# Stick-breaking attention: depth of the transposed-weight ring, gather batching and the lags of the gather and output copies

A Trainium2 kernel in raw Bass, reviewed for correctness before it was run.

## The reference

~~~python
import math
import jax, jax.numpy as jnp
from jax import lax
import numpy as np
D_MODEL = 1024
BATCH = 1
SEQ = 2048
DEPTH = 1
SSM_WIDTH = D_MODEL // 2
SSM_GROUP = 16
SSM_GROUPS = SSM_WIDTH // SSM_GROUP
SSM_STATE = 64
SB_HEAD_DIM = 64
SB_WIDTH = D_MODEL // 2
SB_HEADS = SB_WIDTH // SB_HEAD_DIM
MIX_WIDTH = SSM_WIDTH + SB_WIDTH
IN_WIDTH = SSM_WIDTH + 3 * SB_WIDTH
Q_BLOCK = 128
MEM_LEN = 256
XA_HEADS = 4
XA_HEAD_DIM = 128
XA_WIDTH = XA_HEADS * XA_HEAD_DIM
D_FF = 4 * D_MODEL
NORM_EPS = 1e-6
DT_MIN = 1e-3
DT_MAX = 1e-1
kernel_name = "hymba_s5_stickbreaking_block"
def rmsnorm(x, g):
    xf = x.astype(jnp.float32)
    xf = xf * lax.rsqrt(jnp.mean(xf * xf, axis=-1, keepdims=True) + NORM_EPS)
    return (xf * g.astype(jnp.float32)).astype(x.dtype)
def _linear_recurrence_combine(left, right):
    a_l, b_l = left
    a_r, b_r = right
    return a_r * a_l, a_r * b_l + b_r
def s5_mixer(u, a_re, a_im, log_dt, b_re, b_im, c_re, c_im, d_skip, w_glu):
    bsz, seq, _ = u.shape
    f32 = jnp.float32
    uf = u.astype(f32).reshape(bsz, seq, SSM_GROUPS, SSM_GROUP)
    lam = lax.complex(a_re.astype(f32), a_im.astype(f32))
    dt = jnp.exp(log_dt.astype(f32))[:, None]
    a_bar = jnp.exp(lam * dt)
    b = lax.complex(b_re.astype(f32), b_im.astype(f32))
    b_bar = ((a_bar - 1.0) / lam)[..., None] * b
    c = lax.complex(c_re.astype(f32), c_im.astype(f32))
    bu = jnp.einsum('bsgc,gpc->bsgp', uf.astype(jnp.complex64), b_bar)
    a_seq = jnp.broadcast_to(a_bar[None, None], (1, seq, SSM_GROUPS, SSM_STATE))
    _, states = lax.associative_scan(_linear_recurrence_combine, (a_seq, bu), axis=1)
    y = jnp.einsum('bsgp,gcp->bsgc', states, c).real + d_skip.astype(f32).reshape(SSM_GROUPS, SSM_GROUP) * uf
    y = jax.nn.gelu(y.reshape(bsz, seq, SSM_WIDTH))
    y = y * jax.nn.sigmoid(y @ w_glu.astype(f32))
    return y.astype(u.dtype)
def stick_breaking_attention(q, k, v):
    bsz, seq, h, dh = q.shape
    nblk = seq // Q_BLOCK
    scale = dh ** -0.5
    qb = q.reshape(bsz, nblk, Q_BLOCK, h, dh).transpose(1, 0, 2, 3, 4)
    key_pos = jnp.arange(seq)
    def block(args):
        qi, i = args
        logits = jnp.einsum('bqhd,bkhd->bhqk', qi, k, preferred_element_type=jnp.float32) * scale
        q_pos = i * Q_BLOCK + jnp.arange(Q_BLOCK)
        mask = key_pos[None, :] < q_pos[:, None]
        log_beta = jax.nn.log_sigmoid(logits)
        log_1m_beta = jnp.where(mask, jax.nn.log_sigmoid(-logits), 0.0)
        after = lax.cumsum(log_1m_beta, axis=3, reverse=True) - log_1m_beta
        w = jnp.where(mask, jnp.exp(log_beta + after), 0.0)
        return jnp.einsum('bhqk,bkhd->bqhd', w.astype(v.dtype), v)
    out = lax.map(block, (qb, jnp.arange(nblk)))
    return out.transpose(1, 0, 2, 3, 4).reshape(bsz, seq, h, dh)
def memory_cross_attention(h, mem_n, w_q, w_kv, g_q, g_k, w_o):
    bsz, seq, _ = h.shape
    mlen = mem_n.shape[1]
    q = (h @ w_q).reshape(bsz, seq, XA_HEADS, XA_HEAD_DIM)
    kv = mem_n @ w_kv
    k = kv[..., :XA_WIDTH].reshape(bsz, mlen, XA_HEADS, XA_HEAD_DIM)
    v = kv[..., XA_WIDTH:].reshape(bsz, mlen, XA_HEADS, XA_HEAD_DIM)
    q = rmsnorm(q, g_q)
    k = rmsnorm(k, g_k)
    scores = jnp.einsum('bqhd,bkhd->bhqk', q, k, preferred_element_type=jnp.float32) * (XA_HEAD_DIM ** -0.5)
    p = jax.nn.softmax(scores, axis=-1).astype(v.dtype)
    o = jnp.einsum('bhqk,bkhd->bqhd', p, v).reshape(bsz, seq, XA_WIDTH)
    return o @ w_o
def setup_inputs(seed: int = 0) -> dict:
    key = jax.random.key(seed)
    ks = jax.random.split(key, 32)
    def nrm(k, shape, scale):
        return jax.random.normal(k, shape, jnp.float32) * scale
    def gain(k, shape):
        return 1.0 + 0.01 * jax.random.normal(k, shape, jnp.float32)
    L = DEPTH
    n = jnp.arange(SSM_STATE, dtype=jnp.float32)
    return {
        "x": nrm(ks[0], (BATCH, SEQ, D_MODEL), 1.0),
        "mem": nrm(ks[1], (BATCH, MEM_LEN, D_MODEL), 1.0),
        "g_mix": gain(ks[2], (L, D_MODEL)),
        "w_in": nrm(ks[3], (L, D_MODEL, IN_WIDTH), D_MODEL ** -0.5),
        "ssm_a_re": -0.5 + 0.01 * jax.random.normal(ks[4], (L, SSM_GROUPS, SSM_STATE), jnp.float32),
        "ssm_a_im": jnp.pi * n + 0.01 * jax.random.normal(ks[5], (L, SSM_GROUPS, SSM_STATE), jnp.float32),
        "ssm_log_dt": jax.random.uniform(ks[6], (L, SSM_GROUPS), jnp.float32, math.log(DT_MIN), math.log(DT_MAX)),
        "ssm_b_re": nrm(ks[7], (L, SSM_GROUPS, SSM_STATE, SSM_GROUP), (2 * SSM_GROUP) ** -0.5),
        "ssm_b_im": nrm(ks[8], (L, SSM_GROUPS, SSM_STATE, SSM_GROUP), (2 * SSM_GROUP) ** -0.5),
        "ssm_c_re": nrm(ks[9], (L, SSM_GROUPS, SSM_GROUP, SSM_STATE), 0.5),
        "ssm_c_im": nrm(ks[10], (L, SSM_GROUPS, SSM_GROUP, SSM_STATE), 0.5),
        "ssm_d": nrm(ks[11], (L, SSM_WIDTH), 1.0),
        "ssm_w_glu": nrm(ks[12], (L, SSM_WIDTH, SSM_WIDTH), SSM_WIDTH ** -0.5),
        "sb_g_q": gain(ks[13], (L, SB_HEAD_DIM)),
        "sb_g_k": gain(ks[14], (L, SB_HEAD_DIM)),
        "g_out_ssm": gain(ks[15], (L, SSM_WIDTH)),
        "g_out_sb": gain(ks[16], (L, SB_WIDTH)),
        "w_out": nrm(ks[17], (L, MIX_WIDTH, D_MODEL), MIX_WIDTH ** -0.5),
        "g_xa": gain(ks[18], (L, D_MODEL)),
        "g_mem": gain(ks[19], (L, D_MODEL)),
        "xa_w_q": nrm(ks[20], (L, D_MODEL, XA_WIDTH), D_MODEL ** -0.5),
        "xa_w_kv": nrm(ks[21], (L, D_MODEL, 2 * XA_WIDTH), D_MODEL ** -0.5),
        "xa_g_q": gain(ks[22], (L, XA_HEAD_DIM)),
        "xa_g_k": gain(ks[23], (L, XA_HEAD_DIM)),
        "xa_w_o": nrm(ks[24], (L, XA_WIDTH, D_MODEL), XA_WIDTH ** -0.5),
        "g_mlp": gain(ks[25], (L, D_MODEL)),
        "w_up": nrm(ks[26], (L, D_MODEL, D_FF), D_MODEL ** -0.5),
        "w_down": nrm(ks[27], (L, D_FF, D_MODEL), D_FF ** -0.5),
    }
def reference(x, mem, g_mix, w_in, ssm_a_re, ssm_a_im, ssm_log_dt, ssm_b_re, ssm_b_im,
              ssm_c_re, ssm_c_im, ssm_d, ssm_w_glu, sb_g_q, sb_g_k, g_out_ssm, g_out_sb,
              w_out, g_xa, g_mem, xa_w_q, xa_w_kv, xa_g_q, xa_g_k, xa_w_o, g_mlp, w_up, w_down):
    bsz, seq, _ = x.shape
    for l in range(DEPTH):
        h = rmsnorm(x, g_mix[l])
        proj = h @ w_in[l]
        u = proj[..., :SSM_WIDTH]
        q = proj[..., SSM_WIDTH:SSM_WIDTH + SB_WIDTH].reshape(bsz, seq, SB_HEADS, SB_HEAD_DIM)
        k = proj[..., SSM_WIDTH + SB_WIDTH:SSM_WIDTH + 2 * SB_WIDTH].reshape(bsz, seq, SB_HEADS, SB_HEAD_DIM)
        v = proj[..., SSM_WIDTH + 2 * SB_WIDTH:].reshape(bsz, seq, SB_HEADS, SB_HEAD_DIM)
        y_ssm = s5_mixer(u, ssm_a_re[l], ssm_a_im[l], ssm_log_dt[l], ssm_b_re[l], ssm_b_im[l],
                         ssm_c_re[l], ssm_c_im[l], ssm_d[l], ssm_w_glu[l])
        q = rmsnorm(q, sb_g_q[l])
        k = rmsnorm(k, sb_g_k[l])
        y_sb = stick_breaking_attention(q, k, v).reshape(bsz, seq, SB_WIDTH)
        y = jnp.concatenate([rmsnorm(y_ssm, g_out_ssm[l]), rmsnorm(y_sb, g_out_sb[l])], axis=-1)
        x = x + y @ w_out[l]
        h = rmsnorm(x, g_xa[l])
        mem_n = rmsnorm(mem, g_mem[l])
        x = x + memory_cross_attention(h, mem_n, xa_w_q[l], xa_w_kv[l], xa_g_q[l], xa_g_k[l], xa_w_o[l])
        h = rmsnorm(x, g_mlp[l])
        x = x + jnp.square(jax.nn.relu(h @ w_up[l])) @ w_down[l]
    return x
_drawn_inputs = setup_inputs
def setup_inputs(seed=0):
    import zlib
    import numpy as np
    out = dict(_drawn_inputs(seed))
    spreads = {}
    factors = {'g_mix': 6.438,
     'ssm_a_re': 8.0,
     'sb_g_q': 8.0,
     'sb_g_k': 8.0,
     'g_out_ssm': 8.0,
     'g_out_sb': 8.0,
     'g_xa': 8.0,
     'g_mem': 8.0,
     'xa_g_q': 8.0,
     'xa_g_k': 8.0,
     'g_mlp': 7.411}
    for name, (base, spread) in spreads.items():
        noise = np.random.default_rng([zlib.crc32(name.encode()), seed]).standard_normal(out[name].shape)
        drawn = base * np.exp(spread * noise) if base else spread * noise
        out[name] = __import__('jax').numpy.asarray(drawn.astype(out[name].dtype))
    for name, factor in factors.items():
        out[name] = (out[name] * factor).astype(out[name].dtype)
    return out
~~~

## The kernel before

This version passed the check below.

Parts that the change does not touch are left out, as marked.

~~~python
import math
from contextlib import ExitStack, contextmanager
from concourse import mybir
F32 = mybir.dt.float32
F32R = mybir.dt.float32r
BF16 = mybir.dt.bfloat16
I32 = mybir.dt.int32
ALU = mybir.AluOpType
ACT = mybir.ActivationFunctionType
AX_X = mybir.AxisListType.X
P = 128
BANK = 512
D_MODEL = 1024
SEQ = 2048
SSM_WIDTH = 512
SSM_GROUP = 16
SSM_GROUPS = 32
SSM_STATE = 64
HEADS = 8
HEAD = 64
SB_WIDTH = HEADS * HEAD
MEM = 256
XA_HEADS = 4
XA_HEAD = 128
XA_WIDTH = XA_HEADS * XA_HEAD
D_FF = 4096
EPS = 1e-6
KC = D_MODEL // P
SUB = P // SSM_GROUP
CHUNKS = SEQ // SUB
DMA = 16
# ... lines 32 to 39 left out
def semaphores(nc, prefix):
    used = []
    def sem(name):
        used.append(nc.alloc_semaphore(name=prefix + name))
# ... lines 44 to 66 left out
RSQRT_LINKS = 12
# ... lines 68 to 72 left out
ROUND = 12582912.0
TWO_PI_MID = 0.0019350051879882812
TWO_PI_LOW = 2 * math.pi - 6.28125 - TWO_PI_MID
# ... lines 76 to 87 left out
class ScanInputs:
    LOADS = 12
    def __init__(self, sem, small, spare, early, a_re, a_im, log_dt, b_re, b_im, c_re, c_im):
        G, PC, C = SSM_GROUPS, SSM_STATE, SSM_GROUP
# ... lines 92 to 188 left out
def input_projection(nc, spare, early, scan, x, g_mix, w_in, g_q, g_k, u_dram, q_dram, k_dram, v_dram):
    ROWS = 256
    STEPS = SEQ // ROWS
    with ExitStack() as ctx:
        def sb(name, shape, dt=F32):
            return ctx.enter_context(nc.sbuf_tensor("p_" + name, shape, dt))
        def ps(name, shape):
            return ctx.enter_context(nc.psum_tensor("p_" + name, shape, F32))
# ... lines 197 to 208 left out
        RAW = len(w_raw)
# ... lines 210 to 247 left out
        ACT_TALLIES = [squared, h_hi, qk_squared, qk_hi, copied]
        DVE_TALLIES = [normed, h_lo, qk_normed, qk_lo]
        POOL_TALLIES = [qk_gained]
        PE_TALLIES = [h_turned, product, qk_turned]
        SYNC_TALLIES = qk_stored + v_stored + u_stored
        block = ctx.enter_context(nc.Block())
        W_PIECES = 16
# ... lines 255 to 393 left out
                    act.activation(scan.num[:, 6, :], scan.num[:, 5, :], ACT.Sin).then_inc(sines, 1)
                    act.activation(scan.num[:, 7, :], scan.num[:, 5, :], ACT.Sin, scale=0.5).then_inc(sines, 1)
                square_qk(c, 2)
                if more:
                    high_of_h(c + 1, 0, 1 - b)
                square_qk(c, 3)
                high_qk(c, 0)
                copy_v(c, 0)
                high_qk(c, 1)
                copy_v(c, 1)
                if more:
                    high_of_h(c + 1, 1, 1 - b)
                copy_u(c, 0)
                copy_u(c, 1)
                high_qk(c, 2)
                copy_u(c, 2)
                high_qk(c, 3)
                copy_u(c, 3)
            c_par, more_steps = 0, True
            steps(act, body)
        @block.vector
        def _(dve):
            for tally in DVE_TALLIES:
                tally.start(dve)
            link = Chain(dve, dve_chain)
            def stats_x(c):
                dve.wait_ge(squared.sem, squared.at(c, 2))
                rsqrt_mean(dve, link, xstat[:, 0, :], D_MODEL, xstat[:, 1, :], xstat[:, 2, :], xstat[:, 3, :])
            def norm_x(c, j):
                dve.scalar_tensor_tensor(xt[:, j, :], xt[:, j, :], xstat[:, 2, j:j + 1], g_row[:, :],
                                         ALU.mult, ALU.mult).then_inc(normed.sem, 1)
            def low_of_h(c, j, b):
                dve.wait_ge(h_hi.sem, h_hi.at(c, j + 1))
                dve.tensor_tensor(ht_lo[b][:, :, j * P:(j + 1) * P], th_ps[:, :, :],
                                  ht_hi[b][:, :, j * P:(j + 1) * P].bitcast(F32), ALU.subtract).then_inc(h_lo.sem, 1)
            stats_x(0)
            dve.wait_ge(rows_in, DMA)
            norm_x(0, 0)
            norm_x(0, 1)
            for n in range(W_PIECES):
                dve.wait_ge(w_hi_ready, n + 1)
                k, cols = W_PIECE(n)
                dve.tensor_tensor(w_lo[:, k:k + 2, cols], w_raw[n % RAW].rearrange("p (k f) -> p k f", k=2),
                                  w_hi[:, k:k + 2, cols].bitcast(F32),
                                  ALU.subtract).then_inc(w_split, 1)
                if n == 0:
                    low_of_h(0, 0, 0)
                if n == 2:
                    low_of_h(0, 1, 0)
            def norm_qk(c, j):
                for n in (2 * j, 2 * j + 1):
                    dve.wait_ge(qk_squared.sem, qk_squared.at(c, n + 1))
                    link(dve.tensor_reduce(qstat[:, 0, (n % 2) * HEADS:(n % 2 + 1) * HEADS],
                                           sq[:, n % 2, :].rearrange("p (h d) -> p h d", h=HEADS), AX_X, ALU.add))
                rsqrt_mean(dve, link, qstat[:, 0, :], HEAD, qstat[:, 1, :], qstat[:, 2, :], qstat[:, 3, :])
                for n in (2 * j, 2 * j + 1):
                    dve.wait_ge(qk_turned.sem, qk_turned.at(c - 1, n + 3) if n < 2 else qk_turned.at(c, n - 1))
                    scale = qstat[:, 2, (n % 2) * HEADS:(n % 2 + 1) * HEADS]
                    dve.tensor_tensor(qn[:, n % 2, :].rearrange("p (h d) -> p h d", h=HEADS),
                                      acc[ACC(c_par, n)][:, :].rearrange("p (h d) -> p h d", h=HEADS),
                                      scale[:, :, None].to_broadcast([P, HEADS, HEAD]), ALU.mult
                                      ).then_inc(qk_normed.sem, 1)
            def low_qk(c, m):
                dve.wait_ge(qk_hi.sem, qk_hi.at(c, m + 1))
                dve.tensor_tensor(q_lo[:, m % 2, :, :], tq_ps[m % 2][:, :, :], q_hi[:, m % 2, :, :], ALU.subtract
                                  ).then_inc(qk_lo.sem, 1)
            LINKS = RSQRT_LINKS + 2 * (2 + RSQRT_LINKS)
            def body(c, b, more):
                nonlocal c_par
                c_par = b
                link.begin(c * LINKS + RSQRT_LINKS)
                if more:
                    stats_x(c + 1)
                    norm_x(c + 1, 0)
                else:
                    dve.wait_ge(lam_turned, 2)
                    dve.wait_ge(scan.params_in, scan.LOADS * DMA)
                    dve.wait_ge(sgn_ready, 2)
                    link(dve.tensor_copy(scan.lam, th_ps[:, 0, 0:2 * SSM_GROUPS].rearrange("p (x g) -> p x g", x=2)))
                    scan.angle(dve, link).then_inc(angles, 1)
                    scan.magnitude(dve, link)
                norm_qk(c, 0)
                if more:
                    low_of_h(c + 1, 0, 1 - b)
                    norm_x(c + 1, 1)
                else:
                    dve.wait_ge(sines, 2)
                    scan.coefficients(dve, link)
                    scan.powers(dve, link)
                norm_qk(c, 1)
                low_qk(c, 0)
                low_qk(c, 1)
                if more:
                    low_of_h(c + 1, 1, 1 - b)
                low_qk(c, 2)
                low_qk(c, 3)
                assert link.n == LINKS or not more
            c_par = 0
            steps(dve, body)
        @block.tensor
        def _(pe):
            for tally in PE_TALLIES:
                tally.start(pe)
            pe.wait_ge(ident_ready, 2)
            def turn_h(c, j):
                pe.wait_ge(normed.sem, normed.at(c, j + 1))
                pe.wait_ge(h_lo.sem, h_lo.at(c - 1, 2) if j == 0 else h_lo.at(c, 1))
                for k in range(KC):
                    mm = pe.transpose(th_ps[:, k, :], xt[:, j, k * P:(k + 1) * P], ident[:, :])
                mm.then_inc(h_turned.sem, 1)
            def turn_qk(c, m):
                pe.wait_ge(qk_gained.sem, qk_gained.at(c, m + 1))
                pe.wait_ge(qk_lo.sem, qk_lo.at(c - 1, m + 3) if m < 2 else qk_lo.at(c, m - 1))
                for i in range(HEADS // 2):
                    mm = pe.transpose(tq_ps[m % 2][:, i, :], qn[:, m % 2, i * P:(i + 1) * P], ident[:, :])
                mm.then_inc(qk_turned.sem, 1)
            def await_bank(c, n):
                prev, cc = n - 4, c
                if prev < 0:
                    prev, cc = prev + 10, c - 1
                if prev < 4:
                    pe.wait_ge(qk_normed.sem, qk_normed.at(cc, prev + 1))
                else:
                    pe.wait_ge(copied.sem, copied.at(cc, prev - 3))
            def rows_product(c, b, n):
                j, kind = n % 2, n // 2
                await_bank(c, n)
                pe.wait_ge(w_split, 4 * (kind + 1))
                cols = slice(SSM_WIDTH * (kind + 1), SSM_WIDTH * (kind + 2))
                rows = slice(j * P, (j + 1) * P)
                out = acc[ACC(b, n)][:, :]
                for k in range(KC):
                    pe.matmul(out, ht_hi[b][:, k, rows], w_hi[:, k, cols], start=(k == 0), stop=False)
                    pe.matmul(out, ht_hi[b][:, k, rows], w_lo[:, k, cols], start=False, stop=False)
                    mm = pe.matmul(out, ht_lo[b][:, k, rows], w_hi[:, k, cols], start=False, stop=(k == KC - 1))
                mm.then_inc(product.sem, 1)
            def feature_product(c, b, f):
                await_bank(c, 6 + f)
                pe.wait_ge(w_split, W_PIECES)
                cols = slice(f * P, (f + 1) * P)
                out = acc[ACC(b, 6 + f)][:, 0:ROWS]
                for k in range(KC):
                    pe.matmul(out, w_hi[:, k, cols], ht_hi[b][:, k, :], start=(k == 0), stop=False)
                    pe.matmul(out, w_hi[:, k, cols], ht_lo[b][:, k, :], start=False, stop=False)
                    mm = pe.matmul(out, w_lo[:, k, cols], ht_hi[b][:, k, :], start=False, stop=(k == KC - 1))
                mm.then_inc(product.sem, 1)
            turn_h(0, 0)
            turn_h(0, 1)
            def body(c, b, more):
                pe.wait_ge(h_hi.sem, h_hi.at(c, 2))
                pe.wait_ge(h_lo.sem, h_lo.at(c, 2))
                if not more:
                    pe.wait_ge(scan.params_in, scan.LOADS * DMA)
                    for part in range(2):
                        pe.transpose(th_ps[:, 0, part * SSM_GROUPS:(part + 1) * SSM_GROUPS],
                                     scan.a_rows[:, part, :, :].rearrange("g a p -> g (a p)"),
                                     ident[0:SSM_GROUPS, 0:SSM_GROUPS]).then_inc(lam_turned, 1)
                rows_product(c, b, 0)
                rows_product(c, b, 1)
                rows_product(c, b, 2)
                if more:
                    turn_h(c + 1, 0)
                rows_product(c, b, 3)
                turn_qk(c, 0)
                rows_product(c, b, 4)
                turn_qk(c, 1)
                rows_product(c, b, 5)
                if more:
                    turn_h(c + 1, 1)
                feature_product(c, b, 0)
                feature_product(c, b, 1)
                turn_qk(c, 2)
                feature_product(c, b, 2)
                turn_qk(c, 3)
                feature_product(c, b, 3)
            steps(pe, body)
def W_PIECE(n):
    part = (n // 4 + 1) % 4
    return 2 * (n % 4), slice(part * 512, (part + 1) * 512)
def ACC(parity, n):
    return (10 * parity + n) % 4
def attention_units():
    units = []
    for i in range(SEQ // P):
        tiles = i + 1
        parts = -(-tiles // 4)
        cuts = [tiles * n // parts * P for n in range(parts + 1)]
        for n in range(parts - 1, -1, -1):
            units.append((i, cuts[n], cuts[n + 1], n == parts - 1, n == 0))
    return units
def stick_breaking(nc, q_dram, k_dram, v_dram, yt_dram, ahead):
    BLOCKS = SEQ // P
    HALF = SEQ // 2
    STEPS = HEADS // 2
    SCALE = HEAD ** -0.5
    WIDE = 512
    UNITS = attention_units()
    SLOTS = [(s, a, *u) for s in range(STEPS) for u in UNITS for a in range(2)]
    N = len(SLOTS)
    PER_STEP = N // STEPS
    ZS, ONS, WS, WTS = 5, 6, 8, 12
    LEAD, TURN_LAG, ACT_LAG, DVE_LAG, GATHER_LAG, Y_LAG = 4, 4, 8, 6, 11, 11
    BATCH = 4
    with ExitStack() as ctx:
        def sb(name, shape, dt=F32):
            return ctx.enter_context(nc.sbuf_tensor("a_" + name, shape, dt))
        sem = ctx.enter_context(semaphores(nc, "a_"))
        q_hi, q_lo = [sb(f"q_{part}", [P, SEQ], F32R) for part in ("hi", "lo")]
        k_hi, k_lo = [[sb(f"k_{part}{r}", [P, HALF], F32R) for r in range(3)] for part in ("hi", "lo")]
        v = [[sb(f"v{a}{r}", [P, BLOCKS * HEAD // 2]) for r in range(3)] for a in range(2)]
        ident = sb("ident", [P, P])
        ident16 = sb("ident16", [P, P], BF16)
        never16 = sb("never16", [P, P], BF16)
        yt = sb("yt", [P, 4, BANK])
        on = [sb(f"on{b}", [P, WIDE]) for b in range(ONS)]
        left = [[sb(f"left{a}{b}", [P, SEQ + 1]) for b in range(2)] for a in range(2)]
        w = [sb(f"w{b}", [P, WIDE]) for b in range(WS)]
        wt = [sb(f"wt{b}", [P, WIDE // P, P]) for b in range(WTS)]
        one = sb("one", [P, 1])
        z_ps = [ctx.enter_context(nc.psum_tensor(f"a_ps_z{b}", [P, WIDE], F32)) for b in range(ZS)]
        wt_ps = [ctx.enter_context(nc.psum_tensor(f"a_ps_wt{b}", [P, BANK], F32)) for b in range(2)]
        y_ps = ctx.enter_context(nc.psum_tensor("a_ps_y", [P, BANK], F32))
        ahead_loaded = sem("ahead_loaded")
        constants = sem("constants")
        ones_ready = sem("ones_ready")
        q_loaded = [sem(f"q_loaded{h}") for h in range(2)]
        k_loaded = [sem(f"k_loaded{h}") for h in range(2)]
        v_loaded = [sem(f"v_loaded{h}") for h in range(2)]
        begin_loaded = [sem(f"begin_loaded{a}") for a in range(2)]
        y_stored = [sem(f"y_stored{part}") for part in range(4)]
        scored = sem("scored")
        sig_on = sem("sig_on")
        sig_off = sem("sig_off")
        scanned = sem("scanned")
        weighed = sem("weighed")
        turned = sem("turned")
        copied_a = sem("copied_a")
        copied_d = sem("copied_d")
        pairs_gathered = sem("pairs_gathered")
        y_copied = sem("y_copied")
        groups = [(m, t0, min(4, (s[4] - s[3]) // P - t0)) for m, s in enumerate(SLOTS)
                  for t0 in range(0, (s[4] - s[3]) // P, 4)]
        first_group = [next(i for i, g in enumerate(groups) if g[0] == m) for m in range(N)] + [len(groups)]
        by_act = [g % 3 != 2 for g in range(len(groups))]
        acts_before = [sum(by_act[:g]) for g in range(len(groups) + 1)]
        blocks_of = [s * BLOCKS + i for s, a, i, *_ in SLOTS]
        final_slot = [max(m for m in range(N) if blocks_of[m] == n) for n in range(STEPS * BLOCKS)]
        block = ctx.enter_context(nc.Block())
        def wait(eng, of, count):
            if count > 0:
                eng.wait_ge(of, count)
        def wait_gathered(eng, slots):
            wait(eng, pairs_gathered, (slots + 1) // 2)
        def wait_copied(eng, g):
            wait(eng, copied_a, acts_before[g + 1])
            wait(eng, copied_d, g + 1 - acts_before[g + 1])
        def load_q(eng, step, a, cols, done):
            for part, dst in enumerate((q_hi, q_lo)):
                eng.dma_start(dst[a * HEAD:(a + 1) * HEAD, cols].bitcast(F32),
                              q_dram[2 * step + a, part * HEAD:(part + 1) * HEAD, cols]).then_inc(done, DMA)
        def load_k(eng, step, a, r, to, cols, done):
            for part, dst in enumerate((k_hi[r], k_lo[r])):
                eng.dma_start(dst[a * HEAD:(a + 1) * HEAD, to].bitcast(F32),
                              k_dram[2 * step + a, part * HEAD:(part + 1) * HEAD, cols]).then_inc(done, DMA)
        def load_begin(eng, a, cols, done_q, done_k):
            load_q(eng, 0, a, cols, done_q)
            load_k(eng, 0, a, 0, cols, cols, done_k)
        @block.sync
        def _(sp):
            def load_half(s, half):
                cols = slice(half * HALF, (half + 1) * HALF)
                r = (2 * s + half) % 3
                if s > 0:
                    scores_of_q = final_slot[(s - 1) * BLOCKS + (BLOCKS // 2 - 1 if half == 0 else BLOCKS - 1)] + 1
                    wait(sp, scored, scores_of_q)
                for a in range(2):
                    load_q(sp, s, a, cols, q_loaded[half])
                step_out = s - 1 if half else s - 2
                wait(sp, scored, (step_out + 1) * PER_STEP)
                for a in range(2):
                    load_k(sp, s, a, r, slice(0, HALF), cols, k_loaded[half])
                wait_gathered(sp, (step_out + 1) * PER_STEP)
                for a in range(2):
                    h = 2 * s + a
                    sp.dma_start(v[a][r][:, :].rearrange("p (i d) -> p i d", d=HEAD),
                                 v_dram[cols, h * HEAD:(h + 1) * HEAD].rearrange("(i p) d -> p i d", p=P)).then_inc(v_loaded[half], DMA)
            def store_half(s, half):
                for part in (2 * half, 2 * half + 1):
                    wait(sp, y_copied, (s * BLOCKS + (part + 1) * 4) // 2)
                    sp.dma_start(yt_dram[s * P:(s + 1) * P, part * BANK:(part + 1) * BANK], yt[:, part, :]
                                 ).then_inc(y_stored[part], DMA)
            load_begin(sp, 0, slice(0, BANK), begin_loaded[0], begin_loaded[0])
            for a in range(2):
                sp.dma_start(v[a][0][:, :].rearrange("p (i d) -> p i d", d=HEAD),
                             v_dram[0:HALF, a * HEAD:(a + 1) * HEAD].rearrange("(i p) d -> p i d", p=P)
                             ).then_inc(v_loaded[0], DMA)
            for a in range(2):
                load_begin(sp, a, slice(BANK, HALF), q_loaded[0], k_loaded[0])
            load_half(0, 1)
            ahead.load_first(sp, ahead_loaded)
            for s in range(STEPS):
                store_half(s, 0)
                if s + 1 < STEPS:
                    load_half(s + 1, 0)
                    load_half(s + 1, 1)
                else:
                    sp.wait_ge(y_stored[0], STEPS * DMA)
                    ahead.load_ys(sp, yt_dram, ahead_loaded)
                store_half(s, 1)
            sp.wait_ge(ahead_loaded, ahead.FIRST_LOADS * DMA)
            for part in range(4):
                sp.wait_ge(y_stored[part], STEPS * DMA)
        @block.gpsimd
        def _(pool):
            fill_identity(pool, ident[:, :], constants)
            pool.wait_ge(constants, 2)
            pool.tensor_copy(ident16[:, :], ident[:, :]).then_inc(constants, 1)
            pool.memset(never16[:, :], 0.0).then_inc(constants, 1)
            pool.wait_ge(constants, 4)
            pool.affine_select(out=never16[:, :], in_=never16[:, :], compare_op=ALU.is_gt, fill=-1e30, base=0,
                               pattern=[[-1, P]], channel_multiplier=1).then_inc(constants, 1)
            for m, (s, a, i, k0, k1, first, last) in enumerate(SLOTS):
                at = SEQ - (i + 1) * P
                pool.wait_ge(scanned, m + 1)
                pool.wait_ge(sig_on, m + 1)
                if m >= WS:
                    pool.wait_ge(turned, first_group[m - WS + 1])
                pool.tensor_tensor(w[m % WS][:, 0:k1 - k0], on[m % ONS][:, 0:k1 - k0],
                                   left[a][i % 2][:, at + k0 + 1:at + k1 + 1], ALU.mult).then_inc(weighed, 1)
        @block.scalar
        def _(act):
            load_begin(act, 1, slice(0, BANK), begin_loaded[1], begin_loaded[1])
            def sigmoids(m):
                s, a, i, k0, k1, first, last = SLOTS[m]
                z = z_ps[m % ZS][:, 0:k1 - k0]
                act.wait_ge(scored, m + 1)
                if m >= ONS:
                    act.wait_ge(weighed, m - ONS + 1)
                act.activation(on[m % ONS][:, 0:k1 - k0], z, ACT.Sigmoid, scale=SCALE).then_inc(sig_on, 1)
                act.activation(z, z, ACT.Sigmoid, scale=-SCALE).then_inc(sig_off, 1)
            def copies(m):
                for g in range(first_group[m], first_group[m + 1]):
                    if by_act[g]:
                        _, t0, n = groups[g]
                        act.wait_ge(turned, g + 1)
                        wait_gathered(act, m - WTS + 1)
                        act.activation(wt[m % WTS][:, t0:t0 + n, :], wt_ps[g % 2][:, 0:n * P].rearrange("p (t q) -> p t q", q=P),
                                       ACT.Copy).then_inc(copied_a, 1)
            for m in range(N + ACT_LAG):
                if m < N:
                    sigmoids(m)
                if m >= ACT_LAG:
                    copies(m - ACT_LAG)
        @block.vector
        def _(dve):
            for a in range(2):
                for b in range(2):
                    dve.memset(left[a][b][:, SEQ:SEQ + 1], 1.0).then_inc(ones_ready, 1)
            dve.memset(one[:, :], 1.0).then_inc(ones_ready, 1)
            dve.wait_ge(ones_ready, 5)
            def scan(m):
                s, a, i, k0, k1, first, last = SLOTS[m]
                at = SEQ - (i + 1) * P
                dve.wait_ge(sig_off, m + 1)
                if blocks_of[m] >= 2:
                    dve.wait_ge(weighed, final_slot[blocks_of[m] - 2] + 1)
                if not first:
                    wait(dve, scanned, m - 1)
                dve.tensor_tensor_scan(left[a][i % 2][:, at + k0:at + k1][:, ::-1], z_ps[m % ZS][:, 0:k1 - k0][:, ::-1],
                                       one[:, 0:1].to_broadcast([P, k1 - k0]),
                                       1.0 if first else left[a][i % 2][:, at + k1:at + k1 + 1],
                                       ALU.mult, ALU.bypass).then_inc(scanned, 1)
            def copies(m):
                for g in range(first_group[m], first_group[m + 1]):
                    if not by_act[g]:
                        _, t0, n = groups[g]
                        dve.wait_ge(turned, g + 1)
                        wait_gathered(dve, m - WTS + 1)
                        dve.tensor_copy(wt[m % WTS][:, t0:t0 + n, :],
                                        wt_ps[g % 2][:, 0:n * P].rearrange("p (t q) -> p t q", q=P)
                                        ).then_inc(copied_d, 1)
            def copy_y(m):
                s, a, i, k0, k1, first, last = SLOTS[m]
                if last and a == 1 and i % 2:
                    part = i // 4
                    two = slice((i % 4 - 1) * P, (i % 4 + 1) * P)
                    wait_gathered(dve, m + 1)
                    wait(dve, y_stored[part], s * DMA)
                    dve.tensor_copy(yt[:, part, two], y_ps[:, 0:2 * P]).then_inc(y_copied, 1)
            for m in range(N + Y_LAG):
                if m >= Y_LAG:
                    copy_y(m - Y_LAG)
                if DVE_LAG <= m < N + DVE_LAG:
                    copies(m - DVE_LAG)
                if m < N:
                    scan(m)
        @block.tensor
        def _(pe):
            pe.wait_ge(constants, 5)
            def score(m):
                s, _, i, k0, k1, first, last = SLOTS[m]
                if s == 0 and i == 0:
                    for a in range(2):
                        pe.wait_ge(begin_loaded[a], 4 * DMA)
                elif i == (BANK // P if s == 0 else 0) or i == BLOCKS // 2 and first:
                    half = i // (BLOCKS // 2)
                    pe.wait_ge(q_loaded[half], (s + 1) * 4 * DMA)
                    pe.wait_ge(k_loaded[half], (s + 1) * 4 * DMA)
                wait(pe, scanned, m + 1 - ZS + 1)
                rows = slice(i * P, (i + 1) * P)
                bank = [z_ps[(m + a) % ZS] for a in range(2)]
                ends = [(c0, c1) for c0, c1 in ((k0, min(k1, HALF)), (max(k0, HALF), k1)) if c0 < c1]
                for c0, c1 in ends:
# ... lines 807 to 820 left out
            def turn(m):
                pe.wait_ge(weighed, m + 1)
                for g in range(first_group[m], first_group[m + 1]):
# ... lines 824 to 826 left out
                    for t in range(n):
                        mm = pe.transpose(wt_ps[g % 2][:, t * P:(t + 1) * P], w[m % WS][:, (t0 + t) * P:(t0 + t + 1) * P],
                                          ident[:, :])
                    mm.then_inc(turned, 1)
            def gather(m):
# ... lines 832 to 839 left out
                for t in range(tiles):
# ... lines 841 to 843 left out
                    for a in range(2):
                        mm = pe.matmul(y_ps[a * HEAD:(a + 1) * HEAD, i % 2 * P:(i % 2 + 1) * P], v[a][(2 * s + half) % 3][:, cols],
                                       wt[(m + a) % WTS][:, t, :], start=(first and t == 0), stop=(last and t == tiles - 1))
                mm.then_inc(pairs_gathered, 1)
            for m in range(0, LEAD, 2):
                score(m)
            for m in range(0, N + GATHER_LAG + 1, 2):
                if m + LEAD < N:
                    score(m + LEAD)
                if 0 <= m + 1 - TURN_LAG < N:
                    turn(m + 1 - TURN_LAG)
                if 0 <= m + 2 - TURN_LAG < N:
                    turn(m + 2 - TURN_LAG)
                done = m + 1 - GATHER_LAG
                if 0 <= done < N and done % BATCH == 0:
                    for n in range(done, done + BATCH, 2):
                        gather(n)
def ssm_scan(nc, small, scan, u_dram, y_dram, mem, g_mem, w_kv, g_q, g_k, kt_dram, mv_dram):
    PC = SSM_STATE
    G = SSM_GROUPS
    C = SSM_GROUP
    PAIRS = G // 2
    LO = 64
    US, TS, VS, SS, RS = 3, 4, 3, 3, 3
    MT = MEM // P
    H = XA_HEADS
    with ExitStack() as ctx:
        def sb(name, shape, dt=F32):
            return ctx.enter_context(nc.sbuf_tensor("s_" + name, shape, dt))
        def ps(name, shape):
            return ctx.enter_context(nc.psum_tensor("s_ps_" + name, shape, F32))
# ... lines 875 to 1371 left out
class MixInputs:
    ROWS = 512
    TILES = ROWS // P
    NF = SSM_WIDTH // P
    NCH = ROWS // SUB
    RAW = 4
    W_SB, W_GLU = 4, 2
# ... lines 1379 to 1419 left out
    FIRST_ROWS = 2
    FIRST_LOADS = 2 * NF + 3 + RAW + FIRST_ROWS + 1
class CrossInputs:
    RAW = 4
    TILES = 4
    AHEAD = 3
# ... lines 1426 to 1456 left out
def mix_heads(nc, first, yt_dram, x1_dram, cross, g_xa):
    ROWS, TILES, NF, RAW = first.ROWS, first.TILES, first.NF, first.RAW
    W_SB, W_GLU = first.W_SB, first.W_GLU
    STEPS = SEQ // ROWS
    PRODUCTS = 2 * TILES
    with ExitStack() as ctx:
        def sb(name, shape, dt=F32):
            return ctx.enter_context(nc.sbuf_tensor("m_" + name, shape, dt))
        def ps(name, shape):
            return ctx.enter_context(nc.psum_tensor("m_ps_" + name, shape, F32))
# ... lines 1467 to 1521 left out
        ACT_TALLIES = [gelued, g_high, gated, y2_squared, y2_high, ys_squared, ys_high]
        DVE_TALLIES = [skipped, y2_ready, y2_low, y2_normed, ys_normed, ys_low, added]
        PE_TALLIES = [glued, y2_summed, ys_summed, made]
        block = ctx.enter_context(nc.Block())
        POOL_TALLIES = [g_low, y2_folded, ys_folded]
        W_PIECES = W_GLU + KC
# ... lines 1528 to 1694 left out
        def _(dve):
# ... lines 1696 to 1724 left out
            LINKS = 2 * (1 + RSQRT_LINKS)
# ... lines 1726 to 1863 left out
class UpInputs:
    ROWS = 1024
    FB = 256
    SLOTS = 4
    READY = 8
    ONE, TWO, SIX, SEVEN, FOUR, FIVE, THREE = range(7)
    def __init__(self, nc, ctx, small, h_raw, hv_first, w_raw, x2_dram, x2_sums, g_mlp, w_up):
        def sb(name, shape, dt=F32):
            return ctx.enter_context(nc.sbuf_tensor("h_" + name, shape, dt))
        KH = KC // 2
# ... lines 1874 to 1921 left out
def cross_attention(nc, cross, x1_dram, kt_dram, mv_dram, w_q, w_o, x2_dram, x2_sums, up):
    TILES = cross.TILES
    STEPS = SEQ // (P * TILES)
    H = XA_HEADS
    SCALE = XA_HEAD ** -0.5
    MT = MEM // P
    RAW = cross.RAW
    TRAIL = 2
    with ExitStack() as ctx:
        def sb(name, shape, dt=F32):
            return ctx.enter_context(nc.sbuf_tensor("x_" + name, shape, dt))
        def ps(name, shape):
            return ctx.enter_context(nc.psum_tensor("x_ps_" + name, shape, F32))
# ... lines 1935 to 1978 left out
        UP_FIRST, UP_SECOND = (up.ONE, up.TWO, up.SIX), (up.SEVEN, up.FIVE, up.FOUR)
        UP_ORDER = UP_FIRST + UP_SECOND + (up.THREE,)
# ... lines 1981 to 1994 left out
        TWOS = range(0, KC, 2)
        PIECES = [("q", k) for k in TWOS] + [("o", k) for k in range(H)]
        NP = KC // 2
# ... lines 1998 to 2023 left out
        LINKS = TILES * (1 + 2 + RSQRT_LINKS - 1 + 1 + 1)
# ... lines 2025 to 2032 left out
        def _(sp):
# ... lines 2034 to 2051 left out
            T = STEPS * TILES
# ... lines 2053 to 2407 left out
def mlp(nc, up, x2_dram, w_down, a_dram, out):
    ROWS = up.ROWS
    CHUNKS2 = SEQ // ROWS
    TILES = ROWS // P
    FB = up.FB
    BLOCKS = D_FF // FB
    ALL = CHUNKS2 * BLOCKS
    LAST = ALL - 1
    DEPTH = KC * P
    TOKENS = FB
    DOWN_BLOCKS = SEQ // TOKENS
    DOWN = [ALL + i * DOWN_BLOCKS for i in range(D_FF // DEPTH)]
    END = ALL + len(DOWN) * DOWN_BLOCKS
    BOUNDS = [0, BLOCKS] + DOWN
    KH = KC // 2
    ONE, TWO, SIX, SEVEN, FOUR, FIVE, THREE = range(7)
    PRODUCTS = 7
    with ExitStack() as ctx:
        def sb(name, shape, dt=F32):
            return ctx.enter_context(nc.sbuf_tensor("f_" + name, shape, dt))
        def ps(name, shape):
            return ctx.enter_context(nc.psum_tensor("f_ps_" + name, shape, F32))
# ... lines 2430 to 2436 left out
        PS_A, PS_B, PS_C, PS_D = (b[:, :] for b in bank)
        OUT_BANK = {ONE: PS_A, TWO: PS_B, SIX: PS_C, SEVEN: PS_D, FOUR: PS_A, FIVE: PS_B, THREE: PS_C}
# ... lines 2439 to 2449 left out
        W_SRC, W_SUMS = up.W_SRC, up.W_SUMS
# ... lines 2451 to 2457 left out
        H_SRC = [{ONE: H11, TWO: H21, SIX: T2[c], SEVEN: T3, FOUR: T4[c], FIVE: T1[c], THREE: H22} for c in range(len(BOUNDS))]
        H_SUMS = [{SEVEN: 3, FOUR: 5, FIVE: 6}] + [{SEVEN: 1, SIX: 2, FOUR: 3, FIVE: 4}] * (len(BOUNDS) - 1)
        LOWS = [{ONE: 1, TWO: 2, SIX: 4, SEVEN: 5, FOUR: 6, FIVE: 7, THREE: 8}]
# ... lines 2461 to 2485 left out
        GROWN = [grown[i] for i in (0, 1, 2, 2)]
        block = ctx.enter_context(nc.Block())
        TURN_FROM, TURN_TO = 1, TILES
# ... lines 2489 to 2507 left out
        BOUNDARY = {}
# ... lines 2509 to 2889 left out
def decoder_block(nc, t, out):
    def scratch(name, *shape):
        return nc.dram_tensor(name, shape, F32).ap()
# ... lines 2893 to 2904 left out
    with nc.sbuf_tensor("small", [P, 480], F32) as small:
        with nc.sbuf_tensor("spare", [P, 2, 1024], F32) as spare, nc.sbuf_tensor("early", [P, 3, 1024], F32) as early, \
# ... lines 2907 to 2911 left out
        with nc.sbuf_tensor("h_raw", [P, KC, 1024], F32) as h_raw, nc.sbuf_tensor("hv_u", [P, 2, 1024], F32R) as hv_u, \
                nc.sbuf_tensor("w_raw", [P, 2, 1024], F32) as w_raw, ExitStack() as cross_ctx:
# ... lines 2914 to 2917 left out
            with nc.sbuf_tensor("hv_rest", [P, 6, 1024], F32R) as hv_rest, ExitStack() as ctx, ExitStack() as row_ctx:
                g_row = row_ctx.enter_context(nc.sbuf_tensor("g_row", [P, D_MODEL], F32, side="right"))
# ... lines 2920 to 2927 left out
INPUTS = ("x", "mem", "g_mix", "w_in", "ssm_a_re", "ssm_a_im", "ssm_log_dt", "ssm_b_re", "ssm_b_im", "ssm_c_re",
          "ssm_c_im", "ssm_d", "ssm_w_glu", "sb_g_q", "sb_g_k", "g_out_ssm", "g_out_sb", "w_out", "g_xa", "g_mem",
          "xa_w_q", "xa_w_kv", "xa_g_q", "xa_g_k", "xa_w_o", "g_mlp", "w_up", "w_down")
def kernel(**inputs):
# ... lines 2932 to 2936 left out
    for name in INPUTS:
        a = np.ascontiguousarray(inputs[name])
        arrays[f"in_{name}"] = a
        tensors[name] = nc.dram_tensor(f"in_{name}", a.shape, mybir.dt.from_np(a.dtype), kind="ExternalInput").ap()[0]
    out = nc.dram_tensor("out", (1, SEQ, D_MODEL), F32, kind="ExternalOutput").ap()
# ... lines 2942 to 2945 left out
~~~

## The change

The change shrinks the ring of transposed weight tiles `wt` from 12 to 8 buffers, freeing 8 KiB per partition of SBUF. To let fewer buffers suffice, the TensorEngine now gathers each pair of slots on its own instead of two pairs at a time, and does so sooner (`BATCH` 4 to 2, `GATHER_LAG` 11 to 9). The copy of finished outputs out of PSUM moves forward by the same two slots (`Y_LAG` 11 to 9), so results leave earlier.

~~~diff
--- before.py
+++ after.py
@@ -590,11 +590,11 @@
     UNITS = attention_units()
     SLOTS = [(s, a, *u) for s in range(STEPS) for u in UNITS for a in range(2)]
     N = len(SLOTS)
     PER_STEP = N // STEPS
-    ZS, ONS, WS, WTS = 5, 6, 8, 12
-    LEAD, TURN_LAG, ACT_LAG, DVE_LAG, GATHER_LAG, Y_LAG = 4, 4, 8, 6, 11, 11
-    BATCH = 4
+    ZS, ONS, WS, WTS = 5, 6, 8, 8
+    LEAD, TURN_LAG, ACT_LAG, DVE_LAG, GATHER_LAG, Y_LAG = 4, 4, 8, 6, 9, 9
+    BATCH = 2
     with ExitStack() as ctx:
         def sb(name, shape, dt=F32):
             return ctx.enter_context(nc.sbuf_tensor("a_" + name, shape, dt))
         sem = ctx.enter_context(semaphores(nc, "a_"))
~~~

## The check

The check is the build for the chip, then a run in the instruction-level simulator with its race detector on. The run must end, and the outputs must be finite and agree with the reference within bounds. The ways it can end:

A. it passes
B. a data race: two accesses to the same memory (SBUF, PSUM or DRAM) that nothing orders, a PSUM bank conflict among them
C. a semaphore race: a wait that different increments can meet, or an increment or clear that is not ordered with a wait and can change what the wait sees
D. deadlock or hang: instructions wait on each other for ever, whether the build finds the cycle, the simulator stops, or the run times out
E. NaN or inf turns up in an output or on the way
F. wrong values: finite, but they differ from the reference by more than the check allows
G. a read of memory that was never written or still holds another tile's data, or an access out of bounds
H. the build refuses the kernel: no space, an operand or instruction that the hardware rules do not allow, or a check of the builder such as low-precision accumulation
I. the chip stops the program with an error

## The review, before the run

**Slots and groups.** `attention_units()` gives 40 units, so there are 320 slots, 80 per step. Every unit has at most four tiles, so each slot is exactly one group and `g == m`. Copies go to the VectorEngine where `g % 3 == 2`, otherwise to the ScalarEngine.

**`wt` ring, 8 deep.** The copies write it and `gather` reads it. `wait_gathered(act, m - WTS + 1)` asks for `(m - 6) // 2` pairs. For even m that covers pair (m-8, m-7); for odd m it covers pair (m-9, m-8). Reuse is therefore ordered. The ring is deep enough: at PE trip m, `turn(m-2)` needs the copy of m-4. That copy needs the gather of m-12, and pairs up to m-9 are already gathered. Safe.

**Gather count and loop end.** `done = m + 1 - GATHER_LAG` is m-8, always even, so `done % BATCH == 0` always holds and each trip gathers one pair. The last, done = 318, falls at m = 326, inside `range(0, 330, 2)`. One increment of `pairs_gathered` per pair is kept.

**`z_ps`, `on`, `w`, `left`.** Their depths and waits are unchanged. The score at trip m needs `scan(m)`, and that dependence is still met in ordinary trips.

**`y_ps`.** `copy_y(x)` waits for `wait_gathered(dve, x + 1)`. The next block pair's gather, at trip x+9, follows `score(x+13)`, which waits for `scan(x+9)`. That scan comes after `copy_y(x)` on the VectorEngine. The read is ordered before the overwrite.

**`wt_ps`, two banks, against `Y_LAG`: least trust.** `turn(g)` writes `wt_ps[g % 2]`, so it must wait for the copy of group g-2. That wait is in the omitted lines of `turn`. The version that passed needs it, and `wait_copied` is its natural form.

On the VectorEngine, trip m runs `copy_y(m - Y_LAG)`, then `copies(m - DVE_LAG)`, then `scan(m)`, strictly in program order. The Trainium skill, "PSUM — Partial Sum Buffer", calls that queue strict FIFO.

With the new lags, `copy_y(x)` sits in trip x+9, directly before `copies(x+3)`. It needs the pair (x-1, x), gathered at PE trip x+7. That trip first runs `turn(x+4)` and `turn(x+5)`. `turn(x+5)` needs the copy of group x+3. If group x+3 belongs to the VectorEngine, this closes a cycle.

`copy_y` acts only on the last slot of an odd block with a = 1. In step 0 those slots are 3, 7, 15, 23, 35, 47, 63 and 79. For the first four of them the copies concerned are 6, 10, 18 and 26. Groups 6, 10 and 18 are ScalarEngine copies, and their sigmoids are already fed, so those trips pass. For 26, `26 % 3 == 2`, so the VectorEngine owns it.

Worked out at x = 23 (i = 7, last part, a = 1):
- VectorEngine trip 32: `copy_y(23)` waits for `pairs_gathered >= 12`, which is `gather(22)`. `copies(26)` is the next instruction after it.
- PE trip 30: `score(34)`, `turn(27)`, `turn(28)`, then `gather(22)`.
- `turn(28)` reuses bank 0 of group 26. It needs `copied_d >= 9`, since `acts_before[27]` is 18.
- The ninth VectorEngine copy is group 26, stuck behind `copy_y(23)`.

Neither engine can move.

The old values avoided this. `copy_y(23)` came at trip 34, after `copies(26)` at trip 32. Slot 23 was still gathered at PE trip 30, in the batch that began at 20, because every odd block ends at a slot equal to 3 mod 4. Slot 23's gather did not become earlier at all, while its output copy moved two trips ahead.

**Other points.** `v` buffer reuse counts whole pairs, `k` buffer reuse counts scored slots, and both are unchanged. Shapes, dtypes, matmul flags and numerics do not change. SBUF use falls. No new uninitialised read appears, because each gather should still wait for its copies.

A 1%, B 2%, C 1%, D 94%, E 0%, F 1%, G 0%, H 1%, I 0%.

Forecast: D

## The result

The version deadlocked.

~~~text
DeadlockException: Deadlock detected!
simulate(): machine quiescent with 12 timeline(s) still parked — deadlock:
  core 0 I-10021: parked on DeviceAcquire { device: Engine { engine: PE, component: WAIT_STAGE }, role: OTHER, parts: DeviceParts { mask: 65535, mode: 0 } }
  core 0 I-10021: parked on SemWait { wait: SyncWait { sync_type: semaphore, id: 136, ant_name: Some("a_copied_d"), wait_mode: sem_ge_imm, wait_value: Some(9), wait_reg: None }, receive_overhead_ns: 29 }
  core 0 I-10022: parked on DeviceAcquire { device: Engine { engine: PE, component: WAIT_STAGE }, role: OTHER, parts: DeviceParts { mask: 65535, mode: 0 } }
  core 0 I-10023: parked on DeviceAcquire { device: Engine { engine: PE, component: WAIT_STAGE }, role: OTHER, parts: DeviceParts { mask: 65535, mode: 0 } }
  core 0 I-10025: parked on DeviceAcquire { device: Engine { engine: PE, component: WAIT_STAGE }, role: OTHER, parts: DeviceParts { mask: 65535, mode: 0 } }
  core 0 I-4726: parked on SemWait { wait: SyncWait { sync_type: semaphore, id: 138, ant_name: Some("a_y_copied"), wait_mode: sem_ge_imm, wait_value: Some(4), wait_reg: None }, receive_overhead_ns: 0 }
  core 0 I-4974: parked on SemWait { wait: SyncWait { sync_type: semaphore, id: 132, ant_name: Some("a_scanned"), wait_mode: sem_ge_imm, wait_value: Some(33), wait_reg: None }, receive_overhead_ns: 8 }
  core 0 I-6320: parked on SemWait { wait: SyncWait { sync_type: semaphore, id: 129, ant_name: Some("a_scored"), wait_mode: sem_ge_imm, wait_value: Some(37), wait_reg: None }, receive_overhead_ns: 4 }
  core 0 I-8181: parked on SemWait { wait: SyncWait { sync_type: semaphore, id: 137, ant_name: Some("a_pairs_gathered"), wait_mode: sem_ge_imm, wait_value: Some(12), wait_reg: None }, receive_overhead_ns: 7 }
  core 0 I-8183: parked on DeviceAcquire { device: Engine { engine: DVE, component: WAIT_STAGE }, role: OTHER, parts: DeviceParts { mask: 65535, mode: 0 } }
  Core 0: PE waits for DVE, DVE waits for PE.
  The program has branches, so an instruction said to be still to come may never run.
  Core 0: PE is stuck at I-10021 (Matmult, kernel.py:828): a_copied_d (Sem136) is 8 and must be >= 9. DVE I-8184 (TensorCopy, kernel.py:772) would add 1, but comes 2 instructions after I-8181, where DVE is stuck; 97 more instructions would add to it.
  Core 0: DVE is stuck at I-8181 (TensorCopy, kernel.py:782): a_pairs_gathered (Sem137) is 11 and must be >= 12. PE I-10033 (Matmult, kernel.py:845) would add 1, but comes 11 instructions after I-10021, where PE is stuck; 148 more instructions would add to it.
[cut]
~~~

## The repair

A later version passed the same check. Against the failing version:

~~~diff
--- before.py
+++ after.py
@@ -585,20 +585,20 @@
     BLOCKS = SEQ // P
     HALF = SEQ // 2
     STEPS = HEADS // 2
     SCALE = HEAD ** -0.5
     WIDE = 512
     UNITS = attention_units()
     SLOTS = [(s, a, *u) for s in range(STEPS) for u in UNITS for a in range(2)]
     N = len(SLOTS)
     PER_STEP = N // STEPS
-    ZS, ONS, WS, WTS = 5, 6, 8, 8
-    LEAD, TURN_LAG, ACT_LAG, DVE_LAG, GATHER_LAG, Y_LAG = 4, 4, 8, 6, 9, 9
+    ZS, ONS, WS, WTS = 5, 6, 8, 10
+    LEAD, TURN_LAG, ACT_LAG, DVE_LAG, GATHER_LAG, Y_LAG = 4, 4, 8, 6, 9, 11
     BATCH = 2
     with ExitStack() as ctx:
         def sb(name, shape, dt=F32):
             return ctx.enter_context(nc.sbuf_tensor("a_" + name, shape, dt))
         sem = ctx.enter_context(semaphores(nc, "a_"))
         q_hi, q_lo = [sb(f"q_{part}", [P, SEQ], F32R) for part in ("hi", "lo")]
         k_hi, k_lo = [[sb(f"k_{part}{r}", [P, HALF], F32R) for r in range(3)] for part in ("hi", "lo")]
         v = [[sb(f"v{a}{r}", [P, BLOCKS * HEAD // 2]) for r in range(3)] for a in range(2)]
         ident = sb("ident", [P, P])
~~~

## Why

**The fault.** The line that causes it gives `Y_LAG` the value 9 while `DVE_LAG` stays 6. Together with the order of calls in the VectorEngine loop, it puts an output copy in front of a weight copy that it depends on.

Every slot has at most four tiles, so each slot is one group. Groups with `g % 3 == 2` are copied by the VectorEngine.

**Code order on the VectorEngine.** Trip m issues `copy_y(m - Y_LAG)`, then `copies(m - DVE_LAG)`, then `scan(m)`. With the new lags, trip 32 issues `copy_y(23)` first and `copies(26)` second. Slot 23 ends block 7 with a = 1, so `copy_y` acts there.

**Code order on the TensorEngine.** Trip m issues `score(m + LEAD)`, two turns, then the gather of `m + 1 - GATHER_LAG`. Trip 30 issues `score(34)`, `turn(27)`, `turn(28)`, then `gather(22)`, which covers slots 22 and 23.

**Who waits for whom.**
- `copy_y(23)` runs `wait_gathered(dve, m + 1)`, which is (24 + 1) // 2 = 12 pairs. `gather(22)` would supply the twelfth.
- `gather(22)` stands behind `turn(28)`. That turn reuses the `wt_ps` bank of group 26 and needs its copy. Group 26 is the ninth VectorEngine copy (2, 5, …, 26).
- `copies(26)` stands behind `copy_y(23)`.

**The tool agrees on each number.** The VectorEngine is stuck because `a_pairs_gathered (Sem137) is 11 and must be >= 12`. The TensorEngine is stuck because `a_copied_d (Sem136) is 8 and must be >= 9`, and the copy that would raise it "comes 2 instructions after I-8181". The output store waits for `a_y_copied` to reach 4. Slots 3, 7 and 15 give the first three increments, so `copy_y(23)` would give the fourth. GpSimd waits for `a_scanned` to reach 33, since `scan(32)` stands behind both copies. These other waits are consequences.

The three earlier output copies passed. The groups in question there, 6, 10 and 18, are copied by the ScalarEngine, whose queue `copy_y` does not block.

**Why the old version ran.** `copy_y(23)` came in trip 34, after `copies(26)` in trip 32. With `BATCH` 4 and `GATHER_LAG` 11, `gather(22)` already ran in trip 30. The change moved the output copy two trips earlier and left that gather where it was.

**The repair.** Setting `Y_LAG` back to 11 removes the fault. `copy_y(x)` moves to trip x+11, after `copies(x+3)` in trip x+9, so the copy that `turn(x+5)` needs no longer stands behind the output copy. This cures the cycle, because it changes program order. By the same count `Y_LAG` 10 would also break this cycle; not run.

Raising `WTS` from 8 to 10 is not part of this cure. `copies(26)` with `WTS` 8 asks for only (26 − 6) // 2 = 10 pairs, and 11 had been gathered. By the counts a ring of 8 should run with `Y_LAG` 11; not run. `GATHER_LAG` 9 and `BATCH` 2 stay in the passing version.

**What is not settled.** Both edits were run together, so no run separates them. In the passing version `scan(x+9)` precedes `copy_y(x)`, so the `score` wait no longer orders the next overwrite of `y_ps` behind that copy. The race detector accepted it, but what orders it is not in the printed lines. The exact wait in `turn` is left out too, though the tool shows its semaphore and value.

## On a chip

The chip would hang too: the two engines wait on semaphores that only later instructions in each other's blocked queues can raise. This rests on the code's order and on the Trainium skill, "PSUM — Partial Sum Buffer", which states that VectorE queues are strict FIFO and that matmuls start and complete in program order.

## The review in hindsight

The review was right, and its worked case matches the tool's values: 12 pairs, nine VectorEngine copies, and the block at `copy_y(23)`.

The deciding step was to set the order inside one VectorEngine trip against the order inside one TensorEngine trip, and then ask which engine owns group x+3: "`26 % 3 == 2`, so the VectorEngine owns it." That also explains why slots 3, 7 and 15 pass, so a check of the first output copies alone would have found nothing.

It inferred the wait in the omitted lines of `turn` from the two-bank reuse and from `wait_copied`; the tool confirmed it. It also saw that `gather(22)` stayed at trip 30 in both versions, which shows that the earlier output copy had no earlier gather behind it. No real flaw shows in the review.

## What to carry to other kernels

When a lag in a software pipeline shrinks, write out each engine's calls for one trip in program order. For every wait, check that what the producer needs first does not stand behind the waiter in the waiter's own queue.

Where work alternates between engines by a modulus, test every residue at the trips where the rare action fires. Here three output copies passed before the fourth met a copy owned by its own engine.

A smaller lag for a producer need not bring each result earlier when batching changes with it: here the gather of slot 23 stayed in the same trip.
